# A change to a kernel

A Trainium2 kernel in raw Bass. Each change is traced through the code before it is run; then its result is given, and at the end why.

## The inputs

From the reference program:

~~~python
D_MODEL = 1024
BATCH = 1
SEQ = 128
DEPTH = 2
DEC_BATCH = 1
DEC_SEQ = 512
PAST_LEN = 128
GRID_W = 64
N_HEADS = 8
HEAD_K = 128
HEAD_V = 128
HK = N_HEADS * HEAD_K
HV = N_HEADS * HEAD_V
QKV_W = 2 * HK + HV
N_PROJ = QKV_W + HV + 4 * N_HEADS
CONV_K = 5
CHUNK = 64
POOL_WINDOWS = (2, 4, 8, 16)
N_POOL_GROUPS = 4
GC = D_MODEL // N_POOL_GROUPS
D_FF = 2816
N_EXPERTS = 8
TOP_K = 2
D_FF_E = 1408
N_DN = (DEPTH + 1) // 2
N_POOL = DEPTH // 2
N_DENSE = (DEPTH + 1) // 2
N_MOE = DEPTH // 2
ALPHA = (2.0 * DEPTH) ** 0.25
BETA_INIT = (8.0 * DEPTH) ** -0.25
EPS = 1e-6
kernel_name = 'hybrid_deltanet_pool_dit_step'
_drawn_inputs = setup_inputs
def setup_inputs(seed: int = 0) -> dict:
    key = jax.random.key(seed)
    ks = jax.random.split(key, 32)
    f32 = jnp.float32
    def nrm(k, shape, s):
        return jax.random.normal(k, shape, f32) * s
    dt = jnp.exp(jax.random.uniform(ks[12], (N_DN, 2, N_HEADS), f32, math.log(1e-3), math.log(1e-1)))
    return {
        'x_prompt': nrm(ks[0], (BATCH, SEQ, D_MODEL), 1.0),
        'x_sample': nrm(ks[1], (DEC_BATCH, DEC_SEQ, D_MODEL), 1.0),
        'state_dn': nrm(ks[2], (DEC_BATCH, N_DN, 2, N_HEADS, HEAD_K, HEAD_V), 0.1),
        'c': nrm(ks[3], (DEC_BATCH, D_MODEL), 1.0),
        'c_ctx': nrm(ks[4], (D_MODEL,), 1.0),
        'ada_w': nrm(ks[5], (DEPTH, D_MODEL, 6 * D_MODEL), 0.5 * D_MODEL ** -0.5),
        'ada_b': nrm(ks[6], (DEPTH, 6 * D_MODEL), 0.02),
        'ln_g': 1.0 + nrm(ks[7], (DEPTH, 2, D_MODEL), 0.02),
        'ln_b': nrm(ks[8], (DEPTH, 2, D_MODEL), 0.02),
        'dn_w_in': nrm(ks[9], (N_DN, D_MODEL, N_PROJ), D_MODEL ** -0.5),
        'dn_conv': nrm(ks[10], (N_DN, CONV_K, QKV_W), CONV_K ** -0.5),
        'dn_a_log': jnp.log(jax.random.uniform(ks[11], (N_DN, 2, N_HEADS), f32, 1.0, 16.0)),
        'dn_dt_bias': dt + jnp.log(-jnp.expm1(-dt)),
        'dn_norm_g': 1.0 + nrm(ks[13], (N_DN, HEAD_V), 0.02),
        'dn_w_out': nrm(ks[14], (N_DN, HV, D_MODEL), HV ** -0.5 * BETA_INIT),
        'pool_w': nrm(ks[15], (N_POOL, N_POOL_GROUPS, GC, GC), GC ** -0.5 * BETA_INIT),
        'pool_b': nrm(ks[16], (N_POOL, D_MODEL), 0.02),
        'pool_scale': 1.0 + nrm(ks[17], (N_POOL, D_MODEL), 0.02),
        'ffn_w_gu': nrm(ks[18], (N_DENSE, D_MODEL, 2 * D_FF), D_MODEL ** -0.5),
        'ffn_w_down': nrm(ks[19], (N_DENSE, D_FF, D_MODEL), D_FF ** -0.5 * BETA_INIT),
        'moe_router': nrm(ks[20], (N_MOE, D_MODEL, N_EXPERTS), D_MODEL ** -0.5),
        'moe_w_gu': nrm(ks[21], (N_MOE, N_EXPERTS, D_MODEL, 2 * D_FF_E), D_MODEL ** -0.5),
        'moe_w_down': nrm(ks[22], (N_MOE, N_EXPERTS, D_FF_E, D_MODEL), D_FF_E ** -0.5 * BETA_INIT),
    }
def setup_inputs(seed=0):
    import zlib
    import numpy as np
    out = dict(_drawn_inputs(seed))
    spreads = {}
    factors = {'state_dn': 8.0, 'dn_norm_g': 8.0, 'pool_b': 8.0, 'pool_scale': 8.0}
    for name, (base, spread) in spreads.items():
        noise = np.random.default_rng([zlib.crc32(name.encode()), seed]).standard_normal(out[name].shape)
        drawn = base * np.exp(spread * noise) if base else spread * noise
        out[name] = __import__('jax').numpy.asarray(drawn.astype(out[name].dtype))
    for name, factor in factors.items():
        out[name] = (out[name] * factor).astype(out[name].dtype)
    return out
~~~

## The kernel

This version passes the check below. Parts that the changes do not touch are left out, as marked.

~~~python
from contextlib import ExitStack
import numpy as np
import concourse.bass as bass
from concourse import mybir
F32 = mybir.dt.float32
F32R = mybir.dt.float32r
I32 = mybir.dt.int32
U32 = mybir.dt.uint32
ALU = mybir.AluOpType
ACT = mybir.ActivationFunctionType
AX = mybir.AxisListType
P = 128
D = 1024
KD = D // P
T = 5
NT = T * P
H = 8
# ... lines 18 to 22 left out
EPS = 1e-6
RING = 3
LEVELS = 7
SLOTS = 18
# ... lines 27 to 30 left out
CHUNKS = 4
# ... lines 32 to 93 left out
def backbone(nc, A, out_prompt, out_sample, out_state, mod_dram, xs_dram, ys_dram, xpark, combo_dram):
    with ExitStack() as ctx:
        def sb(name, shape, dt=F32):
            return ctx.enter_context(nc.sbuf_tensor(name, shape, dt))
# ... lines 98 to 106 left out
        x = sb("x", [P, T, D])
# ... lines 108 to 122 left out
        gates5 = sb("gates5", [P, 12, T, 16])
        ss = sb("ss", [P, 8, T])
        mhalf = sb("mhalf", [P, T])
        lnst = sb("lnst", [P, T, 2, 6])
        lnmv = sb("lnmv", [P, T, 2])
        rstd = sb("rstd", [P, 2, T])
        ctx = ExitStack()
# ... lines 130 to 135 stand in the diff
        marks = sb("marks", [P, 8, T])
        tiles_before = sb("tiles_before", [P, 3, T + 4, 8])
        tbl = sb("tbl", [P, 2, 16], I32)
        pos = sb("pos", [P, 2, T], I32)
        gates2 = sb("gates2", [P, 2, T])
# ... lines 141 to 186 left out
        combo = flat[:, P:P + 15 * KD].rearrange("p (r i) -> p r i", i=KD)
# ... lines 188 to 190 left out
        sc2, sh2 = first_rows[:, 0:2, :], first_rows[:, 2:4, :]
        h_tile, ln0_g, ln0_b = second_rows[:, 0:2, :], second_rows[:, 2, :], second_rows[:, 3, :]
        ctx = ExitStack()
        end_rows = sb("end_rows", [P, KD, NT])
        norm_rows = sb("norm_rows", [P, KD, NT])
        sb("end_second", [P, T, D])
        yA = sb("yA", [P, T, D])
        yB = hrow
        def end_row(r):
            return end_rows[:, 2 * r:2 * r + 2, P:NT]
# ... lines 201 to 265 left out
        names = """consts_in x_in small_in once_ps cond_ready ada_ps ada_sb bias_in mod_out mod_zero
            slot_free modcol_ready xt_ps xt_ready xh_ready xl_ready z_ready gate_step gate_act q_k_v_ps conv_in conv_step
            silu_done tok_ps sq_done v_ready ss_ps chunk_high chunk_low_dve chunk_low_pool wm_step ss_done rn_step qkn head_ps qkT_ready
            gram_ps gram_sb gm_ready decay_ps ex_ready a_step w_step inv_init inv_swapped off_ready vt_ps vt_sb
            upd_x_ps upd_y_ps inv_upd r_ready kdec_ready u_ps wt_ps u_sb wt_sb s_read_ps s_add_ps vn_ready o_upd
# ... lines 271 to 277 stand in the diff
        slot_loaded = [[sem(f"slot_loaded{i}_{half}") for half in ("first", "second")] for i in range(RING)]
        ada_in = [sem(f"ada_in{i}") for i in range(RING)]
# ... lines 280 to 288 left out
        ring_of[0].base = 8 + CHUNKS * H + OUT_SLOTS
# ... lines 290 to 294 left out
        def col_bc(ap):
            return ap.to_broadcast([P, T, P])
        def mat_bc(m):
            return cmat(m, 1).to_broadcast([P, T, P])
        def halves(b):
            return slice(HB * b, HB * b + HB)
        def diag_bc(m, d):
            return cmat(m, 1)[:, :, halves(d)].to_broadcast([P, T, HB])
# ... lines 303 to 305 left out
        LB = AB0
# ... lines 307 to 320 left out
            return rn, rc
        def this_expert(eng, rn, rc):
# ... lines 323 to 328 stand in the diff
        @block.sync
        def _(sp):
            ring = Ring()
            sp.dma_start(cm[:, 0:POOL, :], A["consts"][:, 0:POOL, :]).then_inc(S["consts_in"], 16)
            sp.dma_start(condr[0:8, :], A["c_ctx"].rearrange("(k p) -> k p", p=P)).then_inc(S["small_in"], 16)
            sp.dma_start(condr[8:16, :], A["c"][0].rearrange("(k p) -> k p", p=P)).then_inc(S["small_in"], 16)
            sp.dma_start(convr[:, :], A["dn_conv"][0].rearrange("j (c p) -> (j c) p", p=P)).then_inc(S["small_in"], 16)
            def quarters(dst, src):
                n, w = dst.shape[1] // 2, dst.shape[2] // 2
                if n:
                    return [(dst[:, 0:n, :], src[:, 0:n, :]), (dst[:, n:2 * n, :], src[:, n:2 * n, :])]
                return [(dst[:, :, 0:w], src[:, :, 0:w]), (dst[:, :, w:2 * w], src[:, :, w:2 * w])]
            def fill(k, parts, i=0, per=0, l=None):
# ... lines 342 to 347 left out
                for half, pieces in enumerate(parts(ring.slot(k))):
                    if l is not None:
                        sp.wait_ge(slot_split[half], k + 1 + i * per + 36 * l)
                    for dst, src in pieces:
                        sp.dma_start(dst, src).then_inc(slot_loaded[ring.slot(k)][half], 16)
# ... lines 353 to 365 left out
            sp.dma_start(x[:, 0, :], A["x_prompt"][0]).then_inc(S["x_in"], 16)
            sp.dma_start(x[:, 1:T, :], A["x_sample"][0].rearrange("(t p) d -> p t d", p=P)).then_inc(S["x_in"], 16)
# ... lines 368 to 370 left out
            sp.dma_start(cmd[:, :, :], A["consts"][:, N_CONST:, :]).then_inc(S["consts_in"], 16)
            sp.dma_start(wab[:, :, :], A["dn_w_in"][0].rearrange("(k p) n -> p k n", p=P)[:, :, 4096:4128]).then_inc(S["small_in"], 16)
            sp.dma_start(rw[:, :, :], A["moe_router"][0].rearrange("(k p) n -> p k n", p=P)).then_inc(S["small_in"], 16)
            sp.dma_start(dtb[:, :], A["dn_dt_bias"][0].rearrange("d h -> (d h)").partition_broadcast(P)).then_inc(S["small_in"], 16)
            sp.dma_start(alog[:, :], A["dn_a_log"][0].rearrange("d h -> (d h)").partition_broadcast(P)).then_inc(S["small_in"], 16)
            sp.dma_start(ngcol[:, :], A["dn_norm_g"][0].rearrange("(p o) -> p o", o=1)).then_inc(S["small_in"], 16)
# ... lines 377 to 394 left out
            def out_load(k, half, n, h):
                s = out_ring.slot(k)
                for dst, src in quarters(wring[:, s, 2 * half:2 * half + 2, :],
                                         A["dn_w_out"][0].rearrange("(k p) n -> p k n", p=P)[:, h:h + 2, 512 * n:512 * n + 512]):
                    sp.dma_start(dst, src).then_inc(slot_loaded[s][half], 16)
# ... lines 400 to 408 left out
            for hd in range(H):
                for b, ahead in enumerate((2, 3, None, 4, 5)):
# ... lines 411 to 415 left out
                    elif ahead and q < CHUNKS * H + RING:
                        k = q - CHUNKS * H
                        sp.wait_ge(S["slot_free"], 2 * (KD + CHUNKS * H + k + 1))
# ... lines 419 to 424 left out
            sp.dma_start(cm[:, POOL:N_CONST, :], A["consts"][:, POOL:N_CONST, :]).then_inc(S["consts_in"], 16)
            sp.dma_start(x[:, 0, :], A["x_prompt"][0]).then_inc(S["x_in"], 16)
            sp.dma_start(x[:, 1:T, :], A["x_sample"][0].rearrange("(t p) d -> p t d", p=P)).then_inc(S["x_in"], 16)
            for half in range(2):
                out_skip(3, half)
            sp.wait_ge(S["slot_free"], 2 * RING + 2 * (KD + CHUNKS * H) + 4)
# ... lines 431 to 433 left out
            ring.base += CHUNKS * H + OUT_SLOTS
            def zero_rows(e, k):
                some = xs_dram[bass.ds((18 * e + k) * 64, 64), :].rearrange("r (c a d) -> (r c) a d", c=2, d=256)
                sp.dma_start(some, zeros[:, :].rearrange("p (o d) -> p o d", o=1).to_broadcast([P, 2, 256]))\
# ... lines 438 to 452 left out
                    n, a = (k - 12) // 3, (k - 12) % 3
                    fill(k, cols512(down_w, 4 * a, 4 if a < 2 else 3, 512 * n), e, 18, l)
            wd = A["ffn_w_down"][0].rearrange("(e f) d -> e f d", f=FE)
            gu0, gu1 = A["ffn_w_gu"][0], A["moe_w_gu"][0]
            def row_load(dst, src, signal):
                sp.dma_start(dst, src.partition_broadcast(P)).then_inc(S[signal], 16)
            sp.wait_ge(S["pool_const"], 3)
            for e in range(2):
                for k in range(18):
                    expert_fill(0, e, k, gu0, wd[e], (e * FE, e * FE + 2 * FE))
                    zero_rows(e, k)
                    if e == 0 and k == 3:
                        sp.wait_ge(S["mod_out"], 32 * 5)
                        for r in range(2):
                            sp.dma_start(raw[:, 5 * r:5 * r + 5, :], mod_dram[1, r, 0:5 * D].rearrange("(w p i) -> p w i", w=5, p=P))\
                                .then_inc(S["raw_in"], 16)
                        for i, src in enumerate((A["ln_g"][0, 1], A["ln_b"][0, 1], A["ln_g"][1, 0], A["ln_b"][1, 0],
# ... lines 470 to 477 stand in the diff
            ring.base += 36
            sp.wait_ge(F[0]["gu_ps"], 12 * T)
            sp.wait_ge(S["raw_in"], 16 * 9)
            for i in range(5):
                row_load(rows[:, i, :], combo_dram[i], "mid_rows_in")
            for r in range(2):
                row_load(gs_rows[:, r, :], combo_dram[GS + r], "gs_in")
            sp.wait_ge(F[0]["hT_ps"], 12 * T)
            for r in range(2):
                sp.dma_start(pool_bias[r], combo_dram[BIAS + r:BIAS + r + 1, :]).then_inc(S["pool_bias_in"], 16)
            row_load(g2_mod[0], combo_dram[G2], "h2_rows_in")
            row_load(b2_mod[0], combo_dram[B2], "h2_rows_in")
            wp = A["pool_w"][0].rearrange("g (k p) n -> p (g k) n", p=P)
# ... lines 491 to 493 left out
            for k in range(2):
                for half, pieces in enumerate(parts(ring.slot(k))):
                    for split in slot_split:
                        sp.wait_ge(split, 37 + k)
                    for dst, src in pieces:
                        sp.dma_start(dst, src).then_inc(slot_loaded[ring.slot(k)][half], 16)
# ... lines 500 to 511 left out
            for t in range(T):
                sp.dma_start(xpark[t * P:(t + 1) * P, :], x[:, t, :]).then_inc(S["x_parked"], 16)
# ... lines 514 to 521 left out
            for r, src in enumerate((mod_dram[1, 0, 5 * D:6 * D], mod_dram[1, 1, 5 * D:6 * D], A["ln_g"][1, 1], A["ln_b"][1, 1])):
                sp.dma_start(end_row(r), src.partition_broadcast(P).rearrange("p (a n) -> p a n", a=2)).then_inc(S["end_rows"], 16)
# ... lines 524 to 533 left out
            sp.wait_ge(S["x_parked"], 16 * T)
            sp.dma_start(x[:, :, :], xpark.rearrange("(t p) d -> p t d", p=P)).then_inc(S["x_back"], 16)
            for t in range(T):
                sp.wait_ge(S["end_out"], 2 * t + 2)
# ... lines 538 to 540 left out
        def _(pe):
# ... lines 542 to 754 left out
            def inversion(h):
                nx = h + 1 < H
# ... lines 757 to 819 left out
            def scan(h):
                nx = h + 1 < H
# ... lines 822 to 906 left out
                pe.wait_ge(S["h_tiles"], 2 * t + 2)
# ... lines 908 to 1135 left out
        def _(pool):
# ... lines 1137 to 1162 left out
            def o_scale(h):
                pool.wait_ge(S["sso_done"], 2 * h + 2)
                pool.tensor_tensor(ss[:, 7, :], ss[:, 6, :], mhalf[:, :], ALU.pow).then_inc(S["rno_step"], 1)
# ... lines 1166 to 1209 left out
            for h in range(H):
                for n in range(2):
                    off_mask(h, n)
                if h:
                    o_scale(h - 1)
# ... lines 1215 to 1231 left out
                    off_mask(h, n)
                if h + 1 < H:
                    gate_masks(h + 1)
# ... lines 1235 to 1252 stand in the diff
            pool.memset(cnt[:, 0, 16:24], 1.0)
            for i in range(T):
                ins = pool.memset(marks[:, :, i], P * i + 0.5 if i else -0.5)
            ins.then_inc(S["pool_const"], 1)
            for t in range(T):
                pool.wait_ge(S["ln_step"], T + 2 * t + 2)
                pool.tensor_scalar(rstd[:, 0, t:t + 1], lnmv[:, t, 1:2], EPS, None, ALU.add).then_inc(S["ln_rstd"], 1)
                pool.wait_ge(S["ln_rstd"], 2 * t + 1)
                pool.tensor_tensor(rstd[:, 1, t:t + 1], rstd[:, 0, t:t + 1], mhalf[:, 0:1], ALU.pow).then_inc(S["ln_rstd"], 1)
# ... lines 1262 to 1272 left out
            def root(t, stats, done):
                pool.wait_ge(S["ln_step"], stats)
                pool.tensor_scalar(rstd[:, 0, t:t + 1], lnmv[:, t, 1:2], EPS, None, ALU.add).then_inc(S["ln_rstd"], 1)
                pool.wait_ge(S["ln_rstd"], done - 1)
                pool.tensor_tensor(rstd[:, 1, t:t + 1], rstd[:, 0, t:t + 1], mhalf[:, 0:1], ALU.pow).then_inc(S["ln_rstd"], 1)
# ... lines 1278 to 1289 left out
            total = pool.value_load(tbl[0:1, 1, 8:9], min_val=8, max_val=SLOTS - 1)
# ... lines 1291 to 1296 left out
            for t in range(T):
                for i, dst in enumerate((yA, yB)):
                    pool.indirect_dma_start(dst[:, t, :], None, ys_dram[:, :],
# ... lines 1300 to 1307 stand in the diff
        def _(act):
            act.sem_inc(S["oT_ready"], 1)
# ... lines 1310 to 1318 left out
            def load_bias(g):
                layer, c0 = MOD_GROUPS[g]
                for r in range(2):
                    act.dma_start(mod_rows(g, r), A["ada_b"][layer][c0:c0 + 2048].rearrange("(j n) -> j n", n=512))\
                        .then_inc(S["bias_in"], 16)
            def store_mod(g):
                layer, c0 = MOD_GROUPS[g]
                act.wait_ge(S["ada_sb"], 1 + last_burst(g))
                for r in range(2):
                    act.dma_start(mod_dram[layer, r, c0:c0 + 2048].rearrange("(j n) -> j n", n=512), mod_rows(g, r))\
                        .then_inc(S["mod_out"], 16)
# ... lines 1330 to 1332 left out
            def x_high(t):
                act.wait_ge(S["xt_ready"], t + 1)
                act.wait_ge(S["xt_upper"], t + 1)
                act.activation(xh[:, :, t * P:(t + 1) * P], xT[:, :, t * P:(t + 1) * P], ACT.Copy).then_inc(S["xh_ready"], 1)
            def chunk_high(q):
# ... lines 1338 to 1342 left out
                act.activation(chunk_hi(q)[:, :, :], chunk_of(wring, q), ACT.Copy).then_inc(S["chunk_high"], 1)
            act.wait_ge(S["modcol_ready"], 1)
            for t in range(T):
                r = 1 if t else 0
                act.wait_ge(S["xt_ps"], t + 1)
                for k in range(KD // 2, KD):
                    ins = act.activation(xT[:, k, t * P:(t + 1) * P], PP[t % 4][:, k * P:(k + 1) * P], ACT.Identity,
                                         scale=modcol[:, 1, r, k:k + 1], bias=modcol[:, 0, r, k:k + 1])
# ... lines 1351 to 1357 left out
            act.activation(gates5[:, SPA, :, :], gates5[:, SPA, :, :], ACT.Exp, scale=-1.0).then_inc(S["gate_act"], 1)
            act.activation(gates5[:, TMP, :, :], gates5[:, AB0, :, :], ACT.Exp, scale=-1.0).then_inc(S["gate_act"], 1)
            act.activation(alog[:, :], alog[:, :], ACT.Exp).then_inc(S["gate_act"], 1)
            act.wait_ge(S["gate_act"], 1)
            act.activation(gates5[:, SPB, :, :], gates5[:, SPA, :, :], ACT.Ln, bias=1.0).then_inc(S["gate_act"], 1)
            act.wait_ge(S["gate_step"], 8)
            act.activation(gates5[:, LB, :, :], gates5[:, TMP, :, :], ACT.Ln).then_inc(S["gate_act"], 1)
            def conv_input(h, pos):
                act.wait_ge(S["q_k_v_ps"], CHUNKS * h + pos + 1)
# ... lines 1367 to 1374 left out
                act.activation(cbuf[:, c, 6 + HALF:6 + NT], bank(b1)[:, 0:HALF], ACT.Copy).then_inc(S["conv_in"], 1)
            def z_silu(h):
                act.wait_ge(S["q_k_v_ps"], CHUNKS * h + 4)
                if h >= 5:
                    act.wait_ge(S["mod_out"], 32 * (2 if h == 5 else 3))
# ... lines 1380 to 1386 left out
            def k_squares(h):
# ... lines 1388 to 1390 left out
                act.activation(sq[:, 0:NT], PP[2][:, 0:NT], ACT.Square).then_inc(S["sq_done"], 1)
            def q_squares(h):
                act.wait_ge(S["silu_done"], 3 * h + 2)
                act.wait_ge(S["ss_done"], 2 * h + 1)
                act.activation(sq, cv_of(0, h), ACT.Square).then_inc(S["sq_done"], 1)
            def k_columns(h):
# ... lines 1397 to 1399 left out
                act.activation(kT, PP[2][:, 0:NT], ACT.Copy).then_inc(S["qkT_ready"], 1)
            def grams(h, i):
# ... lines 1402 to 1407 left out
                act.activation(qk if i else kk, PP[3 - i][:, 0:NT], ACT.Copy).then_inc(S["gram_sb"], 1)
            def decay_a(h, d):
# ... lines 1410 to 1412 left out
                for t in range(T):
                    cols = slice(t * P, (t + 1) * P)
                    ins = act.activation(ex[:, EXA[d], cols], PP[3 - d][:, cols], ACT.Exp,
                                         bias=gates5[:, LB, t, h + 8 * d:h + 8 * d + 1])
# ... lines 1417 to 1420 left out
            def v_tokens(h):
# ... lines 1422 to 1424 left out
                act.activation(vv, PP[3][:, 0:NT], ACT.Copy).then_inc(S["v_ready"], 1)
            def vt_copy(h, n):
# ... lines 1427 to 1429 left out
                act.activation(vt[rows_of, d, :], PP[d][rows_of, 0:NC], ACT.Copy).then_inc(S["vt_sb"], 1)
            def out_square(h):
                act.wait_ge(S["o_upd"], 18 * (h + 1))
                if h + 1 < H:
                    act.wait_ge(S["gram_ps"], 2 * (h + 2))
                act.activation(sqo, oacc, ACT.Square).then_inc(S["sqo_done"], 1)
            def inversion(h):
                nx = h + 1 < H
                if h:
                    act.wait_ge(S["s_read_ps"], 8 * h)
# ... lines 1440 to 1445 stand in the diff
                    conv_input(h + 1, 0)
                vt_copy(h, 4)
# ... lines 1448 to 1450 left out
                if nx:
                    chunk_high(CHUNKS * (h + 1) + 2)
                vt_copy(h, 8)
                vt_copy(h, 9)
                if nx:
# ... lines 1456 to 1458 left out
                if nx:
                    chunk_high(CHUNKS * (h + 1) + 3)
# ... lines 1461 to 1464 left out
                if h + 2 < H:
                    chunk_high(CHUNKS * (h + 2))
                if nx:
                    z_silu(h + 1)
# ... lines 1469 to 1474 stand in the diff
                    k_squares(h + 1)
                for d in range(2):
                    act.wait_ge(S["u_ps"], h * 2 + (d + 1))
                    act.activation(u_all(d), PP[d][:, 0:NT], ACT.Copy).then_inc(S["u_sb"], 1)
                for d in range(2):
                    act.wait_ge(S["wt_ps"], h * 2 + (d + 1))
                    act.activation(wT(d), PP[d][:, 0:NT], ACT.Copy).then_inc(S["wt_sb"], 1)
                for d in range(2):
                    act.wait_ge(S["s_add_ps"], h * 10 + (d + 1))
                    act.wait_ge(S["state_out"], h * 32 + 1)
                    act.activation(state_new[:, d, :], bank(2 * d + 1)[:, 0:P], ACT.Copy).then_inc(S["sp_ready"], 1)
# ... lines 1486 to 1488 left out
                if nx:
# ... lines 1490 to 1537 left out
            def ffn(l):
# ... lines 1539 to 1619 left out
                else:
# ... lines 1621 to 1625 left out
                    for t in range(1, T):
                        with act.If(n0 > t):
                            if t == 1:
                                act.wait_ge(S["xs_scattered"], 160)
                                act.wait_ge(S["x_parked"], 16 * T)
# ... lines 1631 to 1633 left out
                def expert(e, n, c):
                    n2 = T
                    for j in range(6):
                        high_after(4 * j, e, c, n)
                        if l and j == 1:
                            act.wait_ge(S["xs_scattered"], 160)
                            act.wait_ge(S["x_parked"], 16 * T)
# ... lines 1641 to 1676 left out
            for t in range(T):
# ... lines 1678 to 1680 left out
                act.activation(pT[:, t % 2, :], PP[t % 2][:, :], ACT.Copy).then_inc(S["poolT_sb"], 1)
            def first_high(k, s):
                act.wait_ge(slot_loaded[ring_of[1].slot(k)][s], ring_of[1].loaded(k))
                act.activation(whi[:, 2 * k + s, :, :], wring[:, ring_of[1].slot(k), 2 * s:2 * s + 2, :], ACT.Copy)\
# ... lines 1685 to 1687 left out
            for t in range(T):
# ... lines 1689 to 1692 left out
                act.activation(hcol[:, :, t * P:(t + 1) * P], PP[t % 2][:, :].rearrange("p (k t) -> p k t", k=KD), ACT.Copy)\
                    .then_inc(S["hcol_ready"], 1)
            act.wait_ge(S["once_ps"], 6 + T - 1)
            act.activation(lgT[:, 0:512], PP[3][0:8, 0:512], ACT.Copy).then_inc(S["hcol_ready"], 1)
            act.wait_ge(S["hcol_ps"], T + 1)
            act.activation(iota, bank(4)[:, 0:P], ACT.Copy).then_inc(S["hcol_ready"], 1)
            act.wait_ge(S["once_ps"], 6 + T)
            act.activation(lgT[:, 512:NT], PP[3][0:8, 512:NT], ACT.Copy).then_inc(S["hcol_ready"], 1)
# ... lines 1701 to 1709 stand in the diff
            dve.tensor_copy(convw[:, :, :].rearrange("p j c -> p (j c)"), PP[3][:, 512:632]).then_inc(S["mod_zero"], 1)
            dve.memset(xinvT[:, :, :, :], 0.0)
            dve.memset(cs[:, :, :], 0.0).then_inc(S["mod_zero"], 1)
# ... lines 1713 to 1724 left out
                dve.tensor_tensor(mod_acc(g), mod_acc(g), out, ALU.add).then_inc(S["ada_sb"], 1)
# ... lines 1726 to 1746 left out
            for t in range(T):
                cols = slice(t * P, (t + 1) * P)
                dve.wait_ge(S["xh_ready"], t + 1)
                dve.tensor_tensor(xl[:, :, cols], xT[:, :, cols], xh[:, :, cols].bitcast(F32), ALU.subtract).then_inc(S["xl_ready"], 1)
# ... lines 1751 to 1791 left out
            def k_sums(h):
# ... lines 1793 to 1795 left out
                dve.tensor_scalar(ss[:, 0, :], ss[:, 1, :], EPS, None, ALU.add).then_inc(S["ss_done"], 1)
            def q_sums(h):
                dve.wait_ge(S["ss_ps"], h + 1)
                dve.tensor_scalar(ss[:, 2 + h % 2, :], PP[2][:, 500:505], EPS, EPS * P, ALU.add, ALU.mult).then_inc(S["ss_done"], 1)
# ... lines 1800 to 1831 left out
            def update(h, n):
# ... lines 1833 to 1840 left out
                if n < 10:
                    dve.tensor_tensor(invT[:, d, :], invT[:, d, :], PP[d][:, 0:NC], ALU.subtract).then_inc(S["inv_upd"], 1)
# ... lines 1843 to 1851 left out
                if n < 12:
                    dve.wait_ge(S["upd_y_ps"], h * 10 + (n - 1))
                    dve.tensor_tensor(inv[:, d, :], inv[:, d, :], PP[2 + d][:, 0:NC], ALU.subtract).then_inc(S["inv_upd"], 1)
# ... lines 1855 to 1861 left out
            def out_gated(h):
                dve.wait_ge(S["rno_step"], h + 1)
                dve.tensor_tensor(per_tile(oacc), per_tile(oacc), col_bc(ss[:, 7, :].rearrange("p (t o) -> p t o", o=1)), ALU.mult)\
                    .then_inc(S["og_step"], 1)
            def out_columns(h):
                dve.wait_ge(S["ogT_ps"], h + 1)
                dve.wait_ge(S["z_ready"], h + 1)
                for cols, src in ((slice(0, 512), bank(1)), (slice(512, NT), bank(3)[:, 0:P])):
                    ins = dve.scalar_tensor_tensor(oT[:, h, cols], src, ngcol[:, 0:1], oT[:, h, cols], ALU.mult, ALU.mult)
# ... lines 1871 to 1880 stand in the diff
                mod_add(BURSTS * h)
                swapped_start(h)
# ... lines 1883 to 1886 left out
                if nx:
                    chunk_low(CHUNKS * (h + 1) + 1)
# ... lines 1889 to 1898 left out
                if nx:
                    chunk_low(CHUNKS * (h + 1) + 2)
# ... lines 1901 to 1916 left out
            def scan(h):
                nx = h + 1 < H
# ... lines 1919 to 1923 left out
                for k in range(T):
                    for d in range(2):
                        t = k if d == 0 or k == 0 else T - k
                        tt = slice(t * P, (t + 1) * P)
                        if k:
# ... lines 1929 to 1935 left out
                            else:
                                dve.wait_ge(S["o_upd"], h * 18 + n_o)
                                ins = dve.scalar_tensor_tensor(oacc[:, tt], bank(2 * d)[:, P:2 * P], eg, oacc[:, tt],
                                                               ALU.mult, ALU.add)
                            ins.then_inc(S["o_upd"], 1)
# ... lines 1941 to 1945 left out
                    for d in range(2):
# ... lines 1947 to 1963 left out
                        else:
                            dve.wait_ge(S["o_upd"], h * 18 + n_o)
                            ins = dve.tensor_tensor(oacc[:, tt], oacc[:, tt], bank(2 * d + 1)[:, P:2 * P], ALU.add)
                        ins.then_inc(S["o_upd"], 1)
                        n_o += 1
                    if nx and k == 0:
                        conv(h + 1, 2, 2, 5)
                assert n_o == 18
            for part in range(3):
                conv(0, part, 0, 5)
                if part < 2:
                    chunk_low(part + 2)
# ... lines 1976 to 1988 left out
            def rstep(ins):
                res_n[0] += 1
# ... lines 1991 to 2003 stand in the diff
                dve.wait_ge(S["res_ps"], T * n + t + 1)
                v = rstep(dve.tensor_tensor(tmp, bank(out_bank(n, t)), g1_rows[1 if t else 0][:, cols], ALU.mult))
# ... lines 2006 to 2008 left out
                dve.bn_stats(lnst[:, t, n, :], x[:, t, cols]).then_inc(S["ln_step"], 1)
            def h_row(t):
# ... lines 2011 to 2017 stand in the diff
                dve.wait_ge(S["h_tiles"], 2 * t + 1)
# ... lines 2019 to 2024 stand in the diff
            def add_y(e, a, t):
                b = t if a == 0 or t > 1 else 5 + t
# ... lines 2027 to 2037 left out
            def y_stats(t, a):
                dve.wait_ge(S["ffn_res"], (2 + a) * T + t + 1)
                dve.bn_stats(lnst[:, t, a, :], x[:, t, 512 * a:512 * a + 512]).then_inc(S["ln_step"], 1)
            def mid_rows():
                def pair(w):
                    return raw[:, w:w + 6:5, :]
                def both(r):
                    return raw[:, r:r + 1, :].to_broadcast([P, 2, KD])
                dve.wait_ge(S["raw_in"], 16 * 8)
                dve.scalar_tensor_tensor(combo[:, G1:G1 + 2, :], pair(1), 1.0, both(10), ALU.add, ALU.mult).then_inc(S["combo_step"], 1)
                dve.scalar_tensor_tensor(combo[:, B1:B1 + 2, :], pair(1), 1.0, both(11), ALU.add, ALU.mult).then_inc(S["combo_step"], 1)
                dve.scalar_tensor_tensor(combo[:, G2:G2 + 2, :], pair(4), 1.0, both(12), ALU.add, ALU.mult).then_inc(S["combo_step"], 1)
                dve.scalar_tensor_tensor(combo[:, B2:B2 + 2, :], pair(4), 1.0, both(13), ALU.add, ALU.mult).then_inc(S["combo_step"], 1)
# ... lines 2051 to 2061 stand in the diff
            for t in range(T):
                residual0(0, t)
            def ffn(l):
                f = F[l]
                ring_v = ring_of[l]
                def low(k, e):
# ... lines 2068 to 2070 left out
                    dve.tensor_tensor(wlo[:, hs, :, 0:w], wring[:, ring_v.slot(k), 0:2, 0:w],
                                      whi[:, hs, :, 0:w].bitcast(F32), ALU.subtract).then_inc(slot_split[0], 1)
                def xs_low(i, t, g, b):
                    dve.wait_ge(f["xTh_ready"], 2 * (i + t) + (g + 2))
                    dst = (slice(None), slice(4 * g, 4 * g + 4), slice(t * P, (t + 1) * P))
                    dve.tensor_tensor(xTl[dst], bank(b).rearrange("p (k t) -> p k t", k=4), xTh[dst].bitcast(F32),
                                      ALU.subtract).then_inc(f["xTl_ready"], 1)
                def h_low(q0, n, j):
                    nk = 2 if j < 5 else 1
                    with dve.Fori(0, n) as t:
                        dve.wait_ge(f["hTh_ready"], q0 + t + 2)
                        dve.tensor_tensor(hTl[:, 2 * j:2 * j + nk, bass.ds(t * P, P)],
                                          bank(7)[:, 0:nk * P].rearrange("p (k t) -> p k t", k=nk),
                                          hTh[:, 2 * j:2 * j + nk, bass.ds(t * P, P)].bitcast(F32), ALU.subtract)\
# ... lines 2085 to 2098 left out
                if l == 0:
                    for t in range(T + 2):
                        if t < T:
                            residual0(1, t)
                            dve.wait_ge(S["ln_step"], T + 2 * t + 1)
                            dve.bn_aggr(lnmv[:, t, :], lnst[:, t, :, :].rearrange("p a b -> p (a b)")).then_inc(S["ln_step"], 1)
# ... lines 2105 to 2183 left out
            def pool_residual(t):
                xt = x[:, t, :]
# ... lines 2186 to 2309 left out
            for i, m in enumerate((m1, m2)):
                rts(dve.tensor_tensor(gates2[:, i, :], m.rearrange("p t o -> p (t o)"), rt[:, SUM, :, 4], ALU.mult))
# ... lines 2312 to 2316 left out
            for t in range(T):
                xt = folded(x[:, t, :])
                dve.scalar_tensor_tensor(xt, xt, lnmv[:, t, 0:1], norm_row(0), ALU.subtract, ALU.mult).then_inc(S["x2_step"], 1)
                dve.wait_ge(S["x2_step"], 2 * T + 2 * t + 1)
# ... lines 2321 to 2327 stand in the diff
                    dve.wait_ge(S["end_rows"], 64)
# ... lines 2329 to 2344 stand in the diff
            for t in range(1, T):
                end_residual(t)
                end_norm(t - 1)
            end_norm(T - 1)
_INS = ["x_prompt", "x_sample", "state_dn", "c", "c_ctx", "ada_w", "ada_b", "ln_g", "ln_b", "dn_w_in", "dn_conv",
        "dn_a_log", "dn_dt_bias", "dn_norm_g", "dn_w_out", "pool_w", "pool_b", "pool_scale", "ffn_w_gu",
        "ffn_w_down", "moe_router", "moe_w_gu", "moe_w_down"]
def kernel(**inputs):
# ... lines 2353 to 2356 left out
    arrays, A = {}, {}
    for name in _INS:
        arrays[f"in_{name}"] = _np.ascontiguousarray(inputs[name])
        A[name] = nc.dram_tensor(f"in_{name}", arrays[f"in_{name}"].shape, F32, kind="ExternalInput").ap()
    arrays["in_consts"] = shape_constants()
    A["consts"] = nc.dram_tensor("in_consts", arrays["in_consts"].shape, F32, kind="ExternalInput").ap()
    outs = [nc.dram_tensor(n, s, F32, kind="ExternalOutput").ap()
# ... lines 2364 to 2370 stand in the diff
~~~

## The check

Each version is built for the chip and then run in the instruction-level simulator with its race detector on. The run must end, and the outputs must be finite and agree with the reference within bounds. A version can fail by a data race, a semaphore race, a deadlock, NaN or inf, wrong values, a read of memory that it has not written, or a refusal by the build. The simulator fills memory that was never written with NaN and refuses most reads of bytes that still belong to an earlier tile.

## Change 1, to the kernel above

~~~diff
--- before.py
+++ after.py
@@ -130,6 +130,8 @@
         late_mod = sb("late_mod", [P, 2, 512])
         ctx.close()
         ctx = ctx_all
+        ln0_raw = sb("ln0_raw", [P, 6, KD])
+        ln0_combo = sb("ln0_combo", [P, 4, KD])
         rt = sb("rt", [P, 12, T, 8])
         before = sb("before", [P, 3, T, 12])
         cnt = sb("cnt", [P, 4, 24])
@@ -271,7 +273,7 @@
             s_upd sp_ready state_in state_out sqo_done sso_done rno_step og_step ogT_ps oT_ready res_ps res_step
             ln_step ln_rstd poolT_ps poolT_sb pool_ps route_step route_act final_out pool_const
             xt_upper xs_zero slot_hi hrow_ready xs_scattered x_parked x_back hcol_ps hcol_ready tbl_ready y_in
-            end_rows end_scaled end_res end_out g1_in ln0_rows_in g2_in h_mod h_tiles
+            end_rows end_act end_res end_out g1_in ln0_rows_in g2_in ln0_in h_tiles
             ln0_x ffn_res ksum raw_in combo_step mid_rows_in gs_in pool_bias_in h2_rows_in
             a2_in pw_scaled x2_step """.split()
         S = {n: sem(n) for n in names}
@@ -323,6 +325,10 @@
             return (eng.snap(rn).with_bounds(min_val=1, max_val=T), eng.snap(rc).with_bounds(min_val=0, max_val=SLOTS))
         def next_count(eng, e):
             return eng.value_load(tbl[0:1, 0, bass.ds(e + 1, 1)], min_val=1, max_val=T)
+        def end_scaled(t):
+            return t + 1 if t < 2 else 2 * t
+        def end_squared(t):
+            return 2 * t + 3 if t < T - 1 else 2 * T
         def next_expert(eng, rn, rc, n, n2):
             eng.reg_add(rc, rc, n)
             eng.reg_mov(rn, n2)
@@ -470,8 +476,8 @@
                                                  A["pool_b"][0], A["pool_scale"][0])):
                             sp.dma_start(raw[:, 10 + i, :], src.rearrange("(p i) -> p i", p=P)).then_inc(S["raw_in"], 16)
                 if e == 0:
-                    sp.wait_ge(S["combo_step"], 11)
-                    sp.dma_start(combo_dram.rearrange("r (p i) -> p r i", p=P), combo).then_inc(S["raw_in"], 16)
+                    sp.wait_ge(S["combo_step"], 3 + 11)
+                    sp.dma_start(combo_dram[0:15, :].rearrange("r (p i) -> p r i", p=P), combo).then_inc(S["raw_in"], 16)
                     sp.wait_ge(S["ln0_x"], 2 * T)
                     for r in range(2):
                         row_load(g2_rows[r].rearrange("p a n -> p (a n)"), mod_dram[0, r, 5 * D:6 * D], "g2_in")
@@ -1235,18 +1241,22 @@
                     k_scale(h + 1)
                 if h + 2 < H:
                     chunk_low(CHUNKS * (h + 2))
-            o_scale(H - 1)
             def row_load(dst, src, signal):
                 pool.dma_start(dst, src.partition_broadcast(P)).then_inc(S[signal], 16)
-            pool.wait_ge(S["mod_out"], 32 * 5)
-            pool.wait_ge(S["og_step"], H)
+            pool.wait_ge(S["q_k_v_ps"], CHUNKS * H)
+            pool.wait_ge(S["ln0_in"], 80)
+            for r in range(2):
+                row_load(sc2[:, r, :], combo_dram[15 + r], "ln0_rows_in")
+            pool.wait_ge(S["o_upd"], 18 * (H - 1) + 16)
             for r in range(2):
                 row_load(g1_rows[r], mod_dram[0, r, 2 * D:3 * D], "g1_in")
-            row_load(ln0_g, A["ln_g"][0, 0], "ln0_rows_in")
-            row_load(ln0_b, A["ln_b"][0, 0], "ln0_rows_in")
             for r in range(2):
-                row_load(sc2[:, r, :], mod_dram[0, r, 4 * D:5 * D], "ln0_rows_in")
-                row_load(sh2[:, r, :], mod_dram[0, r, 3 * D:4 * D], "ln0_rows_in")
+                row_load(sh2[:, r, :], combo_dram[17 + r], "ln0_rows_in")
+            o_scale(H - 1)
+            pool.wait_ge(S["og_step"], H)
+            row_load(ln0_g, A["ln_g"][0, 0], "ln0_in")
+            row_load(ln0_b, A["ln_b"][0, 0], "ln0_in")
+            pool.wait_ge(S["mod_out"], 32 * 5)
             pool.memset(before[:, :, :, :], 0.0)
             pool.memset(tiles_before[:, :, :, :], 0.0)
             pool.memset(cnt[:, :, 0:8], 0.0)
@@ -1300,8 +1310,8 @@
                                             bass.IndirectOffsetOnAxis(ap=pos[:, i, t:t + 1].bitcast(U32), axis=0))\
                         .then_inc(yg_in[t], 16)
             for t in range(T):
-                pool.wait_ge(S["ln_step"], 9 * T + 3 * t + 3)
-                pool.tensor_scalar(rstd[:, 0, t:t + 1], lnmv[:, t, 1:2], EPS, None, ALU.add).then_inc(S["ln_rstd"], 1)
+                pool.wait_ge(S["end_act"], end_squared(t))
+                pool.tensor_scalar(rstd[:, 0, t:t + 1], lnst[:, t, 1, 0:1], 1.0 / D, EPS, ALU.mult, ALU.add).then_inc(S["ln_rstd"], 1)
                 pool.wait_ge(S["ln_rstd"], 6 * T + 2 * t + 1)
                 pool.tensor_tensor(rstd[:, 1, t:t + 1], rstd[:, 0, t:t + 1], mhalf[:, 0:1], ALU.pow).then_inc(S["ln_rstd"], 1)
         @block.scalar
@@ -1440,6 +1450,9 @@
                     act.wait_ge(S["s_upd"], 6 * h)
                 for d in range(2):
                     act.dma_start(state[:, d, :], A["state_dn"][0, 0, d, h]).then_inc(S["state_in"], 16)
+                if not nx:
+                    act.wait_ge(S["combo_step"], 3)
+                    act.dma_start(combo_dram[15:19, :].rearrange("r (p i) -> p r i", p=P), ln0_combo[:, :, :]).then_inc(S["ln0_in"], 16)
                 vt_copy(h, 2)
                 vt_copy(h, 3)
                 if nx:
@@ -1469,6 +1482,13 @@
                 for g in range(1, 6):
                     if out_head(g) == h:
                         store_mod(g)
+                if h == 5:
+                    act.wait_ge(S["mod_out"], 96)
+                    for i, c in enumerate((4, 3)):
+                        act.dma_start(ln0_raw[:, 2 * i:2 * i + 2, :],
+                                      mod_dram[0, :, c * D:(c + 1) * D].rearrange("r (p i) -> p r i", p=P)).then_inc(S["ln0_in"], 16)
+                    for i, src in enumerate((A["ln_g"][0, 0], A["ln_b"][0, 0])):
+                        act.dma_start(ln0_raw[:, 4 + i, :], src.rearrange("(p i) -> p i", p=P)).then_inc(S["ln0_in"], 16)
             def scan(h):
                 nx = h + 1 < H
                 if nx:
@@ -1701,9 +1721,16 @@
             act.wait_ge(S["route_step"], 2)
             act.activation(rt[:, 0, :, :], rt[:, 0, :, :], ACT.Exp).then_inc(S["route_act"], 1)
             ffn(1)
+            def square_sum(t):
+                act.wait_ge(S["ln_step"], 9 * T + t + 1)
+                act.activation(yA[:, t, :], x[:, t, :], ACT.Square, bias=lnmv[:, t, 1:2], accum_out=lnst[:, t, 1, 0:1])\
+                    .then_inc(S["end_act"], 1)
             for t in range(T):
                 act.wait_ge(yg_in[t], 32)
-                act.activation(yA[:, t, :], yA[:, t, :], ACT.Copy, scale=gates2[:, 0, t:t + 1]).then_inc(S["end_scaled"], 1)
+                act.activation(yA[:, t, :], yA[:, t, :], ACT.Copy, scale=gates2[:, 0, t:t + 1]).then_inc(S["end_act"], 1)
+                if t:
+                    square_sum(t - 1)
+            square_sum(T - 1)
         @block.vector
         def _(dve):
             dve.wait_ge(S["once_ps"], 2)
@@ -1871,10 +1898,21 @@
                 ins.then_inc(S["oT_ready"], 1)
             def mod_add(b):
                 add_mod(b + 1, bank(1 + 2 * (b % 2)))
+            def ln0_rows():
+                def both(i):
+                    return ln0_raw[:, 4 + i:5 + i, :].to_broadcast([P, 2, KD])
+                dve.wait_ge(S["ln0_in"], 64)
+                for i in range(2):
+                    dve.scalar_tensor_tensor(ln0_combo[:, 2 * i:2 * i + 2, :], ln0_raw[:, 0:2, :], 1.0, both(i), ALU.add, ALU.mult)\
+                        .then_inc(S["combo_step"], 1)
+                dve.wait_ge(S["combo_step"], 2)
+                dve.tensor_tensor(ln0_combo[:, 2:4, :], ln0_combo[:, 2:4, :], ln0_raw[:, 2:4, :], ALU.add).then_inc(S["combo_step"], 1)
             def inversion(h):
                 nx = h + 1 < H
                 if h:
                     out_sums(h - 1)
+                if not nx:
+                    ln0_rows()
                 weights(h, 0)
                 weights(h, 1)
                 q_sums(h)
@@ -1991,13 +2029,6 @@
                 ins.then_inc(S["res_step"], 1)
                 return res_n[0]
             dve.wait_ge(S["x_in"], 64)
-            dve.wait_ge(S["ln0_rows_in"], 96)
-            for r in range(2):
-                part = h_tile[:, r, :]
-                dve.scalar_tensor_tensor(part, sc2[:, r, :], 1.0, ln0_b, ALU.add, ALU.mult).then_inc(S["h_mod"], 1)
-                dve.scalar_tensor_tensor(sc2[:, r, :], sc2[:, r, :], 1.0, ln0_g, ALU.add, ALU.mult).then_inc(S["h_mod"], 1)
-                dve.wait_ge(S["h_mod"], 3 * r + 1)
-                dve.tensor_tensor(sh2[:, r, :], sh2[:, r, :], part, ALU.add).then_inc(S["h_mod"], 1)
             def residual0(n, t):
                 cols = slice(512 * n, 512 * n + 512)
                 tmp = res1 if t % 2 else res0
@@ -2011,7 +2042,7 @@
                 h, r = h_tile[:, t % 2, :], 1 if t else 0
                 dve.wait_ge(S["ln_rstd"], 2 * t + 2)
                 if t == 0:
-                    dve.wait_ge(S["h_mod"], 6)
+                    dve.wait_ge(S["ln0_rows_in"], 64)
                 elif t >= 2:
                     dve.wait_ge(F[0]["xsT_ps"], 2 * (t - 1))
                 dve.scalar_tensor_tensor(h, x[:, t, :], lnmv[:, t, 0:1], sc2[:, r, :], ALU.subtract, ALU.mult).then_inc(S["h_tiles"], 1)
@@ -2019,6 +2050,8 @@
                 dve.scalar_tensor_tensor(h, h, rstd[:, 1, t:t + 1], sh2[:, r, :], ALU.mult, ALU.add).then_inc(S["h_tiles"], 1)
             def x_normal(t):
                 xt = x[:, t, :]
+                if t == 0:
+                    dve.wait_ge(S["ln0_in"], 112)
                 dve.scalar_tensor_tensor(xt, xt, lnmv[:, t, 0:1], ln0_g, ALU.subtract, ALU.mult).then_inc(S["ln0_x"], 1)
                 dve.wait_ge(S["ln0_x"], 2 * t + 1)
                 dve.scalar_tensor_tensor(xt, xt, rstd[:, 1, t:t + 1], ln0_b, ALU.mult, ALU.add).then_inc(S["ln0_x"], 1)
@@ -2051,11 +2084,11 @@
                 dve.tensor_tensor(combo[:, GS:GS + 2, :], pair(2), both(15), ALU.mult).then_inc(S["combo_step"], 1)
                 dve.tensor_scalar(combo[:, AG, :], raw[:, 10, :], ALPHA, None, ALU.mult).then_inc(S["combo_step"], 1)
                 dve.tensor_scalar(combo[:, AG2:AG2 + 2, :], raw[:, 12:14, :], ALPHA, None, ALU.mult).then_inc(S["combo_step"], 1)
-                dve.wait_ge(S["combo_step"], 7)
+                dve.wait_ge(S["combo_step"], 3 + 7)
                 dve.tensor_tensor(combo[:, B1:B1 + 2, :], combo[:, B1:B1 + 2, :], pair(0), ALU.add).then_inc(S["combo_step"], 1)
                 dve.tensor_tensor(combo[:, B2:B2 + 2, :], combo[:, B2:B2 + 2, :], pair(3), ALU.add).then_inc(S["combo_step"], 1)
                 dve.tensor_tensor(combo[:, BIAS:BIAS + 2, :], combo[:, GS:GS + 2, :], both(14), ALU.mult).then_inc(S["combo_step"], 1)
-                dve.wait_ge(S["combo_step"], 10)
+                dve.wait_ge(S["combo_step"], 3 + 10)
                 dve.scalar_tensor_tensor(combo[:, BIAS:BIAS + 2, :], both(11), ALPHA, combo[:, BIAS:BIAS + 2, :], ALU.mult, ALU.add)\
                     .then_inc(S["combo_step"], 1)
             dve.wait_ge(S["g1_in"], 32)
@@ -2321,7 +2354,7 @@
                 dve.scalar_tensor_tensor(xt, xt, rstd[:, 1, t:t + 1], norm_row(1), ALU.mult, ALU.add).then_inc(S["x2_step"], 1)
             def end_residual(t):
                 y, xt = yA[:, t, :], x[:, t, :]
-                dve.wait_ge(S["end_scaled"], t + 1)
+                dve.wait_ge(S["end_act"], end_scaled(t))
                 dve.scalar_tensor_tensor(y, yB[:, t, :], gates2[:, 1, t:t + 1], y, ALU.mult, ALU.add).then_inc(S["end_res"], 1)
                 dve.wait_ge(S["end_res"], 3 * t + 1)
                 if t == 0:
@@ -2329,16 +2362,13 @@
                     dve.wait_ge(S["x2_step"], 4 * T)
                 dve.tensor_tensor(folded(y), folded(y), end_row(1 if t else 0), ALU.mult).then_inc(S["end_res"], 1)
                 dve.wait_ge(S["end_res"], 3 * t + 2)
-                dve.tensor_tensor(xt, xt, y, ALU.add).then_inc(S["end_res"], 1)
+                dve.scalar_tensor_tensor(xt, xt, 1.0, y, ALU.mult, ALU.add, accum_out=lnst[:, t, 0, 0:1]).then_inc(S["end_res"], 1)
                 dve.wait_ge(S["end_res"], 3 * t + 3)
-                for a in range(2):
-                    dve.bn_stats(lnst[:, t, a, :], x[:, t, 512 * a:512 * a + 512]).then_inc(S["ln_step"], 1)
-                dve.wait_ge(S["ln_step"], 9 * T + 3 * t + 2)
-                dve.bn_aggr(lnmv[:, t, :], lnst[:, t, :, :].rearrange("p a b -> p (a b)")).then_inc(S["ln_step"], 1)
+                dve.tensor_scalar(lnmv[:, t, 1:2], lnst[:, t, 0, 0:1], -1.0 / D, None, ALU.mult).then_inc(S["ln_step"], 1)
             def end_norm(t):
                 xt = folded(x[:, t, :])
                 dve.wait_ge(S["ln_rstd"], 6 * T + 2 * t + 2)
-                dve.scalar_tensor_tensor(xt, xt, lnmv[:, t, 0:1], end_row(2), ALU.subtract, ALU.mult).then_inc(S["end_out"], 1)
+                dve.scalar_tensor_tensor(xt, xt, lnmv[:, t, 1:2], end_row(2), ALU.add, ALU.mult).then_inc(S["end_out"], 1)
                 dve.wait_ge(S["end_out"], 2 * t + 1)
                 dve.scalar_tensor_tensor(xt, xt, rstd[:, 1, t:t + 1], end_row(3), ALU.mult, ALU.add).then_inc(S["end_out"], 1)
             end_residual(0)
@@ -2364,7 +2394,7 @@
             for n, s in (("y_prompt", (1, P, D)), ("y_sample", (1, 4 * P, D)), ("new_state", (1, 1, 2, H, P, P)))]
     scratch = [nc.dram_tensor(n, s, F32, kind="Internal").ap()
                for n, s in (("mod_rows", (2, 2, 6 * D)), ("expert_in", (SLOTS * P, D)),
-                            ("expert_out", (SLOTS * P, D)), ("x_parked", (NT, D)), ("mid_rows", (15, D)))]
+                            ("expert_out", (SLOTS * P, D)), ("x_parked", (NT, D)), ("mid_rows", (19, D)))]
     backbone(nc, A, *outs, *scratch)
     r = _run(nc, [arrays], core_ids=[0]).results[0]
     return r["y_prompt"], r["y_sample"], r["new_state"]
~~~

### Trace

1. The hunks in order.
- Allocation: `ln0_raw` [P,6,8] (192 bytes a partition) and `ln0_combo` [P,4,8] (128 bytes) go between `ctx = ctx_all` and `rt`.
- Names: `end_scaled` becomes `end_act`, `h_mod` becomes `ln0_in`.
- Helpers `end_scaled(t)` and `end_squared(t)` are added.
- sync: the `combo_step` wait becomes 3+11, and the store goes to `combo_dram[0:15]`.
- pool, after the heads: row loads are reordered, sc2 and sh2 come from `combo_dram` 15..18, and `o_scale(H - 1)` moves down.
- pool, end: rstd comes from a sum of squares.
- act: a store of `ln0_combo` at head 7, four loads into `ln0_raw` at head 5, and `square_sum`.
- dve: `ln0_rows`, removal of the `h_mod` block, new waits, shifted `combo_step` values, and new end statistics.
- scratch `mid_rows` grows from 15 to 19 rows.

2. End statistics: do the counts agree? act issues scale 0, scale 1, square 0, scale 2, square 1, scale 3, square 2, scale 4, square 3, square 4, so `end_act` takes the values 1 to 10. `end_scaled` gives 1, 2, 4, 6, 8, the values after the five scales. `end_squared` gives 3, 5, 7, 9, then 2*5 = 10. Both match.

3. End data. `lnmv[:, t, 1:2]` receives -sum/D, is the bias of the Square and is added in `end_norm`; the signs agree. `lnst[:, t, 0, 0:1]` is the sum and `lnst[:, t, 1, 0:1]` the sum of squares, both written before they are read. `square_sum(t)` overwrites `yA[:, t, :]` after `ln_step` 9T+t+1, which dve posts after waiting `end_res` 3t+3, the last reader of that tile of yA. `end_norm(t)` writes x after `ln_rstd`, which follows `end_act`, hence after the Square has read x. dve reaches `end_norm(0)` after `end_residual(1)`, which needs only scale 1, already issued before square 0. No cycle.

4. `ln0_in`: four act loads give 64, the act store 80, the two pool loads 112. The fifth DMA is issued after `combo_step` 3, which dve posts after its wait for 64; the pool loads follow a wait for 80. So each of 64, 80 and 112 is met by only one set of increments.

5. `combo_step`: `ln0_rows` posts two, waits 2, posts a third. `mid_rows` posts seven more before `3 + 7`, three more before `3 + 10`, one more for `3 + 11`. The shifts agree. The arithmetic also agrees: rows 15 and 16 hold (1+sc)·g, rows 17 and 18 hold (1+sc)·b + sh, with c = 4 for sc and 3 for sh, as the removed loads had. 19 rows cover 15:19.

6. Could act's `wait_ge(S["combo_step"], 3)` at head 7 close a cycle? dve reaches `ln0_rows` after `out_sums(6)`. The printed start of act's `inversion` holds only two waits and the state loads before it. `vt_copy(7, 2)`, just after, already needs PE work that rests on dve's `weights` and `swapped_start` of head 7, which lie behind `out_sums(6)`. So act's part in `out_sums(6)` was already issued before this point. No new cycle.

7. Source of the `ln0_raw` loads. act waits `mod_out` 96. The stores are those of `range(1, 6)`, 32 each; 160 is the final total, which makes five groups. The earlier `z_silu(6)` in the same `inversion(5)` already waited 96. MOD_GROUPS is left out; with groups in column order, groups 1 and 2 carry columns 2048 to 6143 of layer 0, so 3D to 5D are there. Closed as far as the printed lines go.

8. Pool reordering. `first_rows` and `second_rows` are aliases made on lines left out, so whether `q_k_v_ps` 32 and `o_upd` 142 free those bytes cannot be read here. 142 = 126+16 is posted in scan(7) before the last two updates, and none of the pool waits needs a later pool instruction. `x_normal(0)` waits `ln0_in` 112 for ln0_g and ln0_b.

9. Now the place of the two new tensors. `late_mod = sb("late_mod", [P, 2, 512])` is entered on a fresh ExitStack, and `ctx.close()` frees it at once, so its 4096 bytes a partition go to whatever is allocated next. That was `rt` (1920), `before` (720), `cnt` (384), `marks` (160), `tiles_before` (864), then `tbl`: 4048 bytes of tensors before `tbl`, almost exactly `late_mod`. Now `ln0_raw` comes first: bytes 0 to 191, which are `late_mod[:, 0, 0:48]`, and `ln0_combo` takes bytes 192 to 319, which are `late_mod[:, 0, 48:80]`, on all 128 partitions.

10. How long does `late_mod` live? The definitions of `mod_rows` and `mod_acc` are left out, but the printed lines bound it. Pool places `pool.wait_ge(S["mod_out"], 32 * 5)` directly before `pool.memset(before...)`; in the new order nothing before it needs 160, and `before` lies in the old `late_mod` bytes. So these bytes are guarded until the last modulation stores have read them. `z_silu` protects its own target with 64 and 96 only, that is groups 1 to 3, which leaves groups 4 and 5 for `late_mod`.

11. When are groups 4 and 5 in work? Dve runs `mod_add(BURSTS * h)` in every head's inversion, and act stores group g at `out_head(g)`. Two groups must be stored before `z_silu(5)` in inversion(4), three before `z_silu(6)` in inversion(5). Five groups spread evenly over eight heads put group 4 near heads 5 and 6 and group 5 near the end. The exact heads are not printed.

12. Run head 5. At its end act waits 96, already true, and issues four DMAs into `ln0_raw`. `load_bias` fills the accumulators, `mod_add` does `mod_acc(g) += out` on dve, `store_mod` reads them by DMA. Does any line hold the new writes until group 4's and group 5's accesses are done? 96 covers three groups, not 128 or 160. Does any line hold dve's later `mod_add` until the loads land? The only dve wait on `ln0_in` is in `ln0_rows`, at inversion(7). Inversion(6) accumulates with no wait on these DMAs. Even if group 4 were stored at head 5, its store DMA would be only just issued, and the Trainium skill (DMA page) says that DMAs are ordered only by waiting on the completion semaphore, which 96 does not do for it.

13. Consequence. Either the load overwrites a modulation row in progress, or dve's sum lands on `ln0_raw` before `ln0_rows` reads it. The accesses are to the same SBUF bytes from a DMA and from dve (or the store DMA) with nothing between them. `ln0_combo`, written by dve in inversion(7), similarly meets whatever late group occupies columns 48 to 79. Moving `rt` and the others up by 320 bytes is harmless in itself, since they stay behind the 160 wait.

14. Weighing. Counts, arithmetic and the end statistics hold. The hidden aliases of `first_rows` are a lesser risk. The one definite weakness is that the new buffers inherit bytes of `late_mod` while the late modulation groups still use them, guarded only by `mod_out` 96. The race detector should meet that overlap before any comparison of values. The forecast is a data race, with wrong values as the alternative outcome of the same fault.

Verdict before the run: it fails with a data race (chance of passing: 10 in 100).

### Result

The version failed with a data race.

~~~text
RaceCondition: Single-core race (core 0)
READ(late_mod) without proper synchronization with prior op WRITE(ln0_raw) that updates ln0_in to 16, but this READ only waited on ln0_in >= 0. The prior op is SDMA packets on HWDGE queue of Activation (qActDynamicHW) engines 0,1,2,3,4,5,6,7,8,9,10,11,12,13,14,15 (#40 on engine 0).
Prior Instruction I-17079 : ACT DMACopy wait:S[mod_out]>=96 out=[dt.float32@ln0_raw_set:[[48, 128], [8, 2], [1, 8]]] in=[dt.float32@mod_rows_set+4096:[[8, 128], [6144, 2], [1, 8]]] queue=qActDynamicHW mode=Copy oob_is_err=True cce_op=AluOpType.bypass single_packet=False ant_dge_precooked=True  update:S[ln0_in]+=16
Current Instruction I-21594 : DVE TensorTensor wait:S[ada_sb]>=31 out=[dt.float32@late_mod_set:[[1024, 128], [1, 512]]] in=[dt.float32@late_mod_set:[[1024, 128], [1, 512]], dt.float32@pp0_set+512:[[1024, 128], [1, 512]]] op=AluOpType.add  update:S[ada_sb]++1
~~~

## Trying a fix

Steps 9 to 12 found this: the `ln0_raw` load I-17079, behind `mod_out` 96, meets the `late_mod` accumulation I-21594, behind `ada_sb` 31, on shared bytes. Both new tensors need bytes outside `late_mod`; allocating them before it keeps the old layout from `late_mod` onward, merely shifted.

~~~diff
--- before.py
+++ after.py
@@ -127,10 +127,10 @@
         lnmv = sb("lnmv", [P, T, 2])
         rstd = sb("rstd", [P, 2, T])
+        ln0_raw = sb("ln0_raw", [P, 6, KD])
+        ln0_combo = sb("ln0_combo", [P, 4, KD])
         ctx = ExitStack()
         late_mod = sb("late_mod", [P, 2, 512])
         ctx.close()
         ctx = ctx_all
-        ln0_raw = sb("ln0_raw", [P, 6, KD])
-        ln0_combo = sb("ln0_combo", [P, 4, KD])
         rt = sb("rt", [P, 12, T, 8])
         before = sb("before", [P, 3, T, 12])
~~~

Both tensors stay allocated when `late_mod` takes its slot, so neither shares bytes with it. `rt` and its successors start at the same addresses as in the failing version, and only the temporary top of `late_mod` rises by 320 bytes. The remaining risk is a second fault: the earlier loads into `sc2`, `sh2` and `g1_rows` depend on aliases in left-out lines. That race could have been hidden, so passing is likely but not certain. Chance of passing: 70 in 100.

The patched version stopped with an error in the simulator.

~~~text
RuntimeError: Attempt to update semaphore #200 ln0_in in software dma but it must start at 0 and instead its value is 80
~~~

### A second try, on top of the first

The first fault is gone, and another one that it hid now shows. The message says that a software DMA updates `ln0_in`, which must start at 0 but holds 80. Act's four loads into `ln0_raw` and its store of `ln0_combo` give 5 * 16 = 80, all from the Activation queue. The change then makes pool's `row_load(ln0_g, ...)` and `row_load(ln0_b, ...)` add to the same semaphore. The Trainium skill's DMA page asks for a dedicated semaphore, at 0 on first DMA use. If pool keeps issuing them, a repair has to give the two pool loads one that only pool's DMAs raise. `ln0_rows_in` is such a one, but its 64 must count the `sc2` and `sh2` loads alone, so pool waits for 64 before adding 32. `x_normal(0)` then waits for 96. This needs no additional semaphore.

~~~diff
--- before.py
+++ after.py
@@ -1255,6 +1255,7 @@
             o_scale(H - 1)
             pool.wait_ge(S["og_step"], H)
-            row_load(ln0_g, A["ln_g"][0, 0], "ln0_in")
-            row_load(ln0_b, A["ln_b"][0, 0], "ln0_in")
+            pool.wait_ge(S["ln0_rows_in"], 64)
+            row_load(ln0_g, A["ln_g"][0, 0], "ln0_rows_in")
+            row_load(ln0_b, A["ln_b"][0, 0], "ln0_rows_in")
             pool.wait_ge(S["mod_out"], 32 * 5)
             pool.memset(before[:, :, :, :], 0.0)
@@ -2052,5 +2053,5 @@
                 xt = x[:, t, :]
                 if t == 0:
-                    dve.wait_ge(S["ln0_in"], 112)
+                    dve.wait_ge(S["ln0_rows_in"], 96)
                 dve.scalar_tensor_tensor(xt, xt, lnmv[:, t, 0:1], ln0_g, ALU.subtract, ALU.mult).then_inc(S["ln0_x"], 1)
                 dve.wait_ge(S["ln0_x"], 2 * t + 1)
~~~

Act alone now raises `ln0_in`, to 80, and pool alone raises `ln0_rows_in`: four loads to 64, then two to 96. The last two are ordered after the counted 64, so the wait in `h_row` stays sound. The added pool wait rests only on loads already issued, so it closes no cycle. A later fault may still show in the aliases of `second_rows` or in the end statistics, which the stopped run may not have reached. Chance of passing: 80 in 100.

The patched version passed the check.

The run confirms that nothing behind the two faults fails the check; the patched version was not run on a chip. The patch cures both faults: `ln0_raw` and `ln0_combo` have their own bytes, and `ln0_in` is raised by act's DMAs alone. It adds one order: pool issues the `ln0_g` and `ln0_b` loads only after the four `sc2` and `sh2` loads have landed. The second try's "has to give the two pool loads one that only pool's DMAs raise" is stricter than the message, which asks only that the semaphore start at 0 for a software DMA. "its 64 must count" holds only while `h_row` waits for 64; a wait for 96 there would spare the pool wait.

## Why change 1 failed

The deciding rule comes from the code and the first message: bytes freed by `ctx.close()` go to the next tensors, so their first write has to wait for the last use of `late_mod`. Before the change, `rt`, `before` and their neighbours had them, behind the `mod_out` waits for 160 of sync and pool.

The second fault has its own rule, from the second message and the Trainium skill's DMA page: a software DMA's semaphore has to be 0 at its first use. Before the change pool's `ln0_g` and `ln0_b` loads raised `ln0_rows_in`, which only pool raised.

On a chip. The first fault would do harm too: the load replaces part of a modulation accumulator, or the add changes `ln0_raw` before `ln0_rows` reads it. This is plain aliasing; which of the two happens is not run.

The trace in hindsight. The forecast was right, by the right cause. Steps 9 and 12 decided it: the byte overlap, and the lack of an `ln0_in` wait on dve before inversion(7).

One sentence of step 12 is false: `ln0_rows` does not hold the only dve wait on `ln0_in`, since `x_normal(0)` waits for 112, as step 8 says. That wait comes after all the heads, so the argument stands.

Step 4 counted `ln0_in` rightly but did not ask which queues raise it. It passed over the second fault, which the race hid: act's hardware DMAs had brought it to 80 before pool's software DMAs first used it. So step 14's "The one definite weakness" is false too: there were two.

Steps 10 and 11 were inferred, since `mod_acc`, `MOD_GROUPS` and `out_head` are left out; the first message settles that a `late_mod` add follows the load, but not which group it is. Step 7's column order and step 8's aliases also rest on left-out lines; the patched version keeps the 96 wait and the pool's order of the `sc2`, `g1_rows` and `sh2` loads, and passed. A race on step 13's `ln0_combo` bytes is not named by the message: likely, not run.

To carry over. When a change allocates a tensor after a scratch stack is closed, find the last access to the scratch tensor whose bytes it inherits, and check that the new tensor's first write waits for it. When it moves a DMA's signal to another semaphore, check which queues raise that semaphore, as well as its counts: a software DMA has to find it at 0 at its first use.
